# A change to a kernel

A Trainium2 kernel in raw Bass. Each change is traced through the code before it is run; then its result is given, and at the end why.

## The inputs

From the reference program:

~~~python
D_MODEL = 2048
BATCH = 1
SEQ = 256
DEPTH = 1
DIFF_HEADS = 8
DIFF_D = 64
NSA_HEADS = 8
NSA_KV = 2
NSA_GROUP = NSA_HEADS // NSA_KV
NSA_DK = 128
NSA_DV = 128
CMP_LEN = 32
CMP_STRIDE = 16
CMP_HIDDEN = 256
SLC_LEN = 64
SLC_TOPK = 16
WINDOW = 512
N_BUCKETS = 32
MAX_DISTANCE = 128
D_FF = 5632
CONV_W = 3
Q_BLOCK = 128
EPS = 1e-6
NEG = -1e30
FORCE = 1e30
TINY = 1e-30
DIFF_QK = DIFF_HEADS * 2 * DIFF_D
DIFF_V = DIFF_HEADS * 2 * DIFF_D
NSA_Q = NSA_HEADS * NSA_DK
NSA_K = NSA_KV * NSA_DK
NSA_V = NSA_KV * NSA_DV
N_GATES = NSA_HEADS * 3
SPLIT_SIZES = (DIFF_QK, DIFF_QK, DIFF_V, NSA_Q, NSA_K, NSA_V, NSA_K, NSA_V, NSA_K, NSA_V, N_GATES)
IN_COLS = 2 * DIFF_QK + DIFF_V + NSA_Q + 3 * (NSA_K + NSA_V) + N_GATES
MIX_WIDTH = DIFF_HEADS * 2 * DIFF_D + NSA_HEADS * NSA_DV
N_MIXERS = 2
N_A_LAYERS = (DEPTH + N_MIXERS - 1) // N_MIXERS
N_B_LAYERS = DEPTH // N_MIXERS
HGRN_EXPAND = 128
HGRN_HEADS = D_MODEL // HGRN_EXPAND
HGRN_KEY_DIM = HGRN_HEADS * HGRN_EXPAND
def setup_inputs(seed=0):
    out = dict(first_inputs(seed))
    for name, value in second_inputs(seed + 1).items():
        if name != "x":
            out[name + "_2"] = value
    return out
def setup_inputs(seed=0):
    import zlib
    import numpy as np
    out = dict(_drawn_inputs(seed))
    spreads = {}
    factors = {'lambda_q2': 51.384,
     'cmp_pos_k': 8.0,
     'conv_b': 5.499,
     'hgrn_gnorm_2': 16.437,
     'norm_pre_mix_2': 3.585,
     'norm_post_mix_2': 4.931,
     'norm_pre_ffn_2': 4.331,
     'norm_post_ffn_2': 23.139}
    for name, (base, spread) in spreads.items():
        noise = np.random.default_rng([zlib.crc32(name.encode()), seed]).standard_normal(out[name].shape)
        drawn = base * np.exp(spread * noise) if base else spread * noise
        out[name] = __import__('jax').numpy.asarray(drawn.astype(out[name].dtype))
    for name, factor in factors.items():
        out[name] = (out[name] * factor).astype(out[name].dtype)
    return out
~~~

## The kernel

This version passes the check below. Parts that the changes do not touch are left out, as marked.

~~~python
import math
from contextlib import ExitStack
import concourse.bass as bass
from concourse import mybir
ALU = mybir.AluOpType
ACT = mybir.ActivationFunctionType
F32 = mybir.dt.float32
F32R = mybir.dt.float32r
U8 = mybir.dt.uint8
AX = mybir.AxisListType
P = 128
S = 256
NT = S // P
D = 2048
KT = D // P
GC = 512
CK = 2
RING = 4
CPG = KT // CK
F = 5632
FT = F // P
DCH = FT // CK
# ... lines 23 to 29 left out
DV, KC, VC, KS, VS, KW, VW = 2048, 4096, 4352, 4608, 4864, 5120, 5376
G0 = 5632
NGATE = 24
IN1 = G0 // GC
CMP_L, CMP_STRIDE, HID = 32, 16, 256
NC_ = (S - CMP_L) // CMP_STRIDE + 1
NCG = NSA_KV * NC_
CMP_LPC = CK * GC // HID
# ... lines 38 to 43 left out
HGRP = 5
HCH = HGRP * CPG
# ... lines 46 to 49 left out
T_KC, T_VC, T_DQ, T_DK, T_NQ, T_KS, T_KW = 0, 2, 4, 12, 20, 28, 30
def bass_two_blocks(nc, T):
    with ExitStack() as ctx:
        def sb(name, shape, dt=F32, where=ctx):
            return where.enter_context(nc.sbuf_tensor(name, shape, dt))
        made = {}
        def sem(name):
            if name not in made:
                made[name] = ctx.enter_context(nc.semaphore(name))
            return made[name]
# ... lines 60 to 63 left out
        ident = sb("ident", [P, P])
        gains = sb("gains", [P, 4, KT])
# ... lines 66 to 106 left out
        mix1 = ptok
# ... lines 108 to 115 left out
            gbo1 = sb("gbo1", [P, D], where=r)
        with ExitStack() as r:
            mix2 = sb("mix2", [P, NT, D], where=r)
            gbo2 = sb("gbo2", [P, D], where=r)
# ... lines 120 to 140 left out
        with ExitStack() as r:
            ahi = sb("ahi", [P, KT, S], F32R, r)
            alo = sb("alo", [P, KT, S], F32R, r)
# ... lines 144 to 151 left out
        with ExitStack() as r:
            gbd = sb("gbd", [P, D], where=r)
        acc = [ctx.enter_context(nc.psum_tensor(f"acc{i}", [P, NT, GC], F32)) for i in range(2)]
        tp = [ctx.enter_context(nc.psum_tensor(f"tp{i}", [P, 4, S], F32)) for i in range(2)]
# ... lines 156 to 168 left out
        def load(sp, n, s, src, kk=CK):
# ... lines 170 to 172 left out
            sp.dma_start(dst, src).then_inc(landed[s], 16)
        def split_hi(act, n, s, turn):
# ... lines 175 to 177 left out
            act.activation(whi[:, s, :], raw[:, s, :], ACT.Copy).then_inc(hi_done, 1)
# ... lines 179 to 182 left out
        def products(pe, n, s, out, xhi, xlo, k0, nk, ready=None):
            pe.wait_ge(lo_done, n + 1)
            for k in range(CK):
                kt = k0 + k
                if ready:
                    pe.wait_ge(sem("pre_lo"), lo_ready(ready, kt))
                c = slice(k * GC, (k + 1) * GC)
                for t in range(NT):
# ... lines 191 to 193 left out
                    mm = pe.matmul(out[:, t, :], xl, whi[:, s, c], start=False, stop=(kt == nk - 1))
            mm.then_inc(chunk_used, 1)
# ... lines 196 to 198 left out
        def s_hi(act, ph, i, per, c):
            n = cb[ph] + c + i * per
            split_hi(act, n, c % RING, 16 * (cb[ph] // RING + c // RING + 1) + i * (16 * (per // RING)))
        def s_lo(dve, ph, i, per, c):
            split_lo(dve, cb[ph] + c + i * per, c % RING)
        def s_load(sp, ph, i, per, c, src, kk=CK):
            load(sp, cb[ph] + c + i * per, c % RING, src, kk)
        def w_tile(w, k0, col):
            return w[k0 * P:(k0 + CK) * P, bass.ds(col, GC)].rearrange("(k p) c -> p k c", p=P)
# ... lines 208 to 233 stand in the diff
                    i = dve.tensor_tensor(alo[:, kt, :], turned, hi, ALU.subtract)
                else:
# ... lines 236 to 241 stand in the diff
                if t:
                    act.wait_ge(sem(f"{ph}_sq"), 1)
# ... lines 244 to 247 left out
        def sumsq_dve(dve, ph, k):
            dve.wait_ge(sem(f"{ph}_sq"), NT)
            dve.tensor_scalar(rstd[:, k, :], rstd[:, k, :], 1.0 / D, EPS, ALU.mult, ALU.add)\
               .then_inc(sem(f"{ph}_ms"), 1)
            dve.wait_ge(sem(f"{ph}_root"), 1)
            dve.reciprocal(rstd[:, k, :], rstd[:, k, :]).then_inc(sem(f"{ph}_rstd"), 1)
        def back_load(sp, ph, w, nch):
# ... lines 255 to 270 stand in the diff
            a = acc[(gb[ph] + gg) % 2]
            col = i * (2 * GC) + gg * GC
            for t in range(NT):
                dve.tensor_tensor(ybuf[:, t, bass.ds(col, GC)], a[:, t, :], gain_row[:, bass.ds(col, GC)],
                                  ALU.mult).then_inc(sem(f"{ph}_y"), 1)
        def back_group_act(act, ph, k, i, gg):
            act.wait_ge(sem(f"{ph}_y"), i * 4 + (2 * gg + 2))
            a = acc[(gb[ph] + gg) % 2]
            for t in range(NT):
# ... lines 280 to 301 stand in the diff
            dve.tensor_scalar(prs[:, k, :], prs[:, k, :], 1.0 / D, EPS, ALU.mult, ALU.add)\
               .then_inc(sem(f"{ph}_pms"), 1)
# ... lines 304 to 315 stand in the diff
            return wait
        BODY = 2 * CPG
        def up_load(sp, ph, w):
            def body(i):
                for c in range(BODY):
# ... lines 321 to 327 stand in the diff
                    for t in range(NT):
                        mm = pe.transpose(tp[half][:, k, t * P:(t + 1) * P], utok[half][:, t, k * P:(k + 1) * P],
                                          ident[:, :])
                mm.then_inc(sem(f"{ph}_uturned{half}"), 1)
            def body(i, first):
# ... lines 333 to 338 stand in the diff
                        turn(i - 1, 1)
                    if c == CPG + 1:
                        turn(i, 0)
            body(0, True)
# ... lines 343 to 349 stand in the diff
                for t in range(NT):
                    m = act.activation(utok[half][:, t, :], acc[(gb[ph] + half) % 2][:, t, :], ACT.Copy,
                                       scale=rstd[:, 2 * b + 1, t:t + 1])
                m.then_inc(group_free, 1)
            def centre(i, half):
                act.wait_ge(sem(f"{ph}_uturned{half}"), i + 1)
                act.wait_ge(sem(f"{ph}_hid"), i + 1)
                for k in range(4):
                    ct = i * 4 + (half * FT + k)
                    act.activation(cv[half][:, k, :], tp[half][:, k, :], ACT.Identity,
                                   bias=taps[:, b, 3, bass.ds(ct, 1)],
                                   scale=taps[:, b, 2 - b, bass.ds(ct, 1)]).then_inc(sem(f"{ph}_centre{half}"), 1)
            def nonlinear(i):
                act.wait_ge(sem(f"{ph}_conv0"), i * 8 + 8)
# ... lines 364 to 376 stand in the diff
                    if c == CPG + 3:
                        if first:
                            act.wait_ge(sem(f"{ph}_rstd"), 1)
                        evacuate(i, 0)
                    if c == CPG + 5:
                        centre(i, 0)
            body(0, True)
# ... lines 384 to 392 stand in the diff
                for j, (tap, d) in enumerate((((1, 1), (0, 2)), ((0, 1), (2, -1)))[b]):
                    if j:
                        dve.wait_ge(sem(f"{ph}_conv{half}"), i * 8 + 4)
                    o = slice(d, S) if d > 0 else slice(0, S + d)
                    u = slice(0, S - d) if d > 0 else slice(-d, S)
                    for k in range(4):
                        ct = i * 4 + (half * FT + k)
                        dve.scalar_tensor_tensor(out=cv[half][:, k, o], in0=tp[half][:, k, u],
# ... lines 401 to 409 stand in the diff
                    if c == CPG + 6:
                        convolve(i, 0)
# ... lines 412 to 417 stand in the diff
            with pool.Fori(0, FG) as i:
                pool.wait_ge(sem(f"{ph}_nl"), i + 1)
# ... lines 420 to 439 left out
        def setup_act(act):
            for name, j, r in ROWS:
                src = T[name].rearrange("a (r c) -> (a r) c", c=P) if "norm" in name else T[name][0]
                act.dma_start(pst[r:r + src.shape[0], j, :], src).then_inc(par_in, 16)
# ... lines 444 to 450 left out
        def setup_pool(pool):
            pool.memset(ident[:, :], 0.0).then_inc(sem("ident"), 1)
            pool.wait_ge(sem("ident"), 1)
            pool.memset(tabaug[N_BUCKETS:N_BUCKETS + 1, :], NEG).then_inc(sem("ident"), 1)
            pool.wait_ge(sem("ident"), 2)
            pool.affine_select(out=ident[:, :], in_=ident[:, :], compare_op=ALU.not_equal, fill=1.0, base=0,
                               pattern=[[-1, P]], channel_multiplier=1).then_inc(sem("ident"), 1)
# ... lines 458 to 473 left out
        def setup_pe(pe):
            pe.wait_ge(sem("ident"), 3)
            pe.wait_ge(par_in, N_PAR)
            for j in range(8):
                n = P if j == 0 else 2 * FT
                mm = pe.transpose(acc[0][:, j // 4, j % 4 * P:j % 4 * P + n], pst[0:n, j, :], ident[0:n, 0:n])
            mm.then_inc(sem("par_turned"), 1)
            pe.matmul(acc[1][0:16, 0, 0:TOEP], tabaug[:, :], onehot[:, :], start=True, stop=True)\
              .then_inc(sem("toep_sum"), 1)
        def setup_dve(dve):
            dve.memset(taps[:, 1, 3, :], 0.0)
            dve.wait_ge(sem("ident"), 3)
# ... lines 486 to 491 left out
            dve.tensor_copy(gains[:, :, :].rearrange("p a k -> p (a k)"), a[:, 0, 0:4 * KT]).then_inc(sem("par_ok"), 1)
            dve.tensor_copy(posT[:, :, :].rearrange("p a k -> p (a k)"), a[:, 0, 4 * KT:P]).then_inc(sem("par_ok"), 1)
# ... lines 494 to 496 left out
        def in1_load(sp):
            w = T["w_in"][0]
            def body(i):
                for c in range(BODY):
                    s_load(sp, "in1", i, BODY, c, w_tile(w, CK * (c % CPG), i * (2 * GC) + c // CPG * GC))
            body(0)
            with sp.Fori(1, IN1 // 2) as i:
                body(i)
            for c in range(CPG):
                s_load(sp, "in1", IN1 // 2, BODY, c, w_tile(w, CK * c, (IN1 - 1) * GC))
        def in1_pe(pe):
            pe.wait_ge(sem("par_ok"), 9)
            pe.wait_ge(sem("toep"), 1)
# ... lines 510 to 515 stand in the diff
            half(0, 1)
            with pe.Fori(1, IN1 // 2) as i:
# ... lines 518 to 520 left out
            for c in range(CPG):
                products(pe, cb["in1"] + c + IN1 // 2 * BODY, c % RING, acc[0], ahi, alo, CK * c, KT)
# ... lines 523 to 525 left out
            for t in range(NT):
                mm = pe.matmul(tp[0][:, 2 * t, 0:NGATE], gsum[:, t * P:(t + 1) * P], gfold[:, :], start=True, stop=True)
            mm.then_inc(sem("gate_fold"), 1)
        def gate_sums(pe):
            pe.wait_ge(sem("wg_lo"), 1)
            pe.wait_ge(sem("fold"), 2)
            for kt in range(KT):
                both, hi = wghl[:, kt, :, :].rearrange("p a c -> p (a c)"), wghl[:, kt, 0, :]
                one = (tp[0][0:2 * NGATE, 0, :], both, ahi[:, kt, :])
                two = (tp[0][0:NGATE, 0, :], hi, alo[:, kt, :])
                for j, (o, w, a) in enumerate((two, one) if kt == KT - 1 else (one, two)):
                    mm = pe.matmul(o, w, a, start=(kt == 0 and j == 0), stop=(kt == KT - 1 and j == 1))
            mm.then_inc(sem("gate_sum"), 1)
# ... lines 539 to 546 stand in the diff
                    m = act.activation(ptok[:, t, bass.ds(i * (2 * GC) + h * GC, GC)], acc[h][:, t, :], ACT.Copy,
# ... lines 548 to 556 stand in the diff
                        act.wait_ge(sem("in1_rstd"), 1)
                    if not first and c == 3:
                        evacuate(i - 1, 1)
                    if c == CPG + 3:
                        evacuate(i, 0)
            body(0, True)
            with act.Fori(1, IN1 // 2) as i:
                body(i, False)
            for c in range(CPG):
                s_hi(act, "in1", IN1 // 2, BODY, c)
# ... lines 567 to 569 left out
            act.activation(gsum[:, :], tp[0][0:2 * NGATE, 0, :], ACT.Copy).then_inc(sem("gate_sb"), 1)
            evacuate(IN1 // 2, 0)
            act.wait_ge(sem("gate_fold"), 1)
            for t in range(NT):
                act.activation(gate[:, t, :], tp[0][:, 2 * t, 0:NGATE], ACT.Sigmoid, scale=rstd[:, 0, t:t + 1])\
                   .then_inc(sem("gate"), 1)
# ... lines 576 to 586 stand in the diff
                           .then_inc(sem("wg_lo"), 1)
                        dve.wait_ge(mix_in, N_MIX)
                        dve.tensor_tensor(lam4[:, 0:3:2, :], lam4[:, 0:3:2, :], lam4[:, 1:4:2, :], ALU.mult)\
                           .then_inc(sem("lam_sum"), 1)
                        dve.wait_ge(sem("lam_sum"), 1)
                        dve.tensor_reduce(lamv[:, 0:2], lam4[:, 0:3:2, :], AX.X, ALU.add).then_inc(sem("lam_sum"), 1)
                        dve.tensor_scalar(sub[:, :], sub[:, :], 1.0 - LAM_INIT, None, ALU.mult).then_inc(sem("sub"), 1)
            body(0, True)
            with dve.Fori(1, IN1 // 2) as i:
                body(i, False)
            for c in range(CPG):
                s_lo(dve, "in1", IN1 // 2, BODY, c)
            dve.wait_ge(sem("lam_exp"), 1)
            dve.scalar_tensor_tensor(out=lamv[:, 4:5], in0=lamv[:, 3:4], scalar=-LAM_INIT, in1=lamv[:, 2:3],
                                     op0=ALU.add, op1=ALU.subtract).then_inc(sem("nlam"), 1)
# ... lines 602 to 609 left out
        def m1_load(sp):
            for a, name in enumerate(("cmp_k_w1", "cmp_v_w1")):
                for c in range(CMP_CH):
                    src = T[name][0][c * CMP_LPC * P:(c + 1) * CMP_LPC * P, :].rearrange("(k p) c -> p k c", p=P)
                    s_load(sp, CA, 0, 0, a * CMP_CH + c, src, CMP_LPC)
        def m1_pe(pe):
            pe.wait_ge(group_free, IN1)
            for b in range(8):
# ... lines 618 to 621 left out
                for k in range(4):
                    for t in range(NT):
                        c = TURN[4 * b + k]
                        mm = pe.transpose(tp[(b + 1) % 2][:, k, t * P:(t + 1) * P], ptok[:, t, c:c + P], ident[:, :])
                mm.then_inc(sem("m1_turned"), 1)
            pe.wait_ge(sem("m1_turn_read0"), 4)
            pe.wait_ge(sem("m1_turn_read1"), 4)
            def hidden(c):
# ... lines 630 to 634 left out
                for k in range(CMP_LPC):
# ... lines 636 to 640 left out
                    for j, (o, b_, w) in enumerate((two, one) if l == CMP_L - 1 else (one, two)):
                        mm = pe.matmul(o, b_, w, start=(l == 0 and j == 0), stop=(l == CMP_L - 1 and j == 1))
                mm.then_inc(chunk_used, 1)
            def compress(u):
# ... lines 645 to 647 left out
                if u == 9:
# ... lines 649 to 653 left out
                    mm.then_inc(sem("cmp_fold"), 1)
                if u == 11:
# ... lines 656 to 663 left out
                    mm.then_inc(sem("cmp_kv"), 1)
                if u in (13, 14):
# ... lines 666 to 671 left out
                    mm.then_inc(sem("cmp_sc"), 1)
            def scores(u):
# ... lines 674 to 685 left out
                mm.then_inc(sem("m1_sc"), 1)
            def flat(u):
                return tp[u % 2][:, :, :].rearrange("p k t -> p (k t)")
            def turn(u):
# ... lines 690 to 695 left out
                for m in range(1 if u < 16 else 2):
                    for kt in range(nk // P):
                        c = m * nk + kt * P
                        mm = pe.transpose(flat(u)[:, c:c + P], prb[u % 2][:, m, kt * P:(kt + 1) * P], ident[:, :])
                if u >= 16:
                    mm = pe.transpose(flat(u)[0:NC_, 2 * nk:2 * nk + P], pc[:, qt, h, :], ident[:, :])
                mm.then_inc(sem("m1_turned"), 1)
            def weighted(u):
# ... lines 704 to 707 left out
                if u < 16:
                    for kt in range(nk // P):
                        mm = pe.matmul(o, t[:, kt * P:(kt + 1) * P], ptok[:, kt, DV + h * P:DV + (h + 1) * P],
                                       start=(kt == 0), stop=(kt == nk // P - 1))
                else:
# ... lines 713 to 718 left out
                    mm = pe.matmul(o, t[0:NC_, 2 * nk:2 * nk + P], vcmp[:, g, :], start=False, stop=True)
                mm.then_inc(sem("m1_pv"), 1)
# ... lines 721 to 730 left out
        def m1_act(act):
            act.wait_ge(sem("skew_out"), 16)
            for b in range(0, 8, 2):
                act.wait_ge(sem("m1_turned"), b + 1)
                act.activation(qkT[:, 4 * b:4 * b + 4, :], tp[1][:, :, :], ACT.Copy).then_inc(sem("m1_turn_read0"), 1)
            for a in range(2):
                act.wait_ge(sem("blk"), 4 * a + 4)
                act.activation(blkhl[:, a, :, 0, :], blk[:, a, :, :], ACT.Copy).then_inc(sem("blk_hi"), 1)
            s_hi(act, CA, 0, 0, 0)
            s_hi(act, CA, 0, 0, 1)
            def compress(u):
                if u == 7:
                    act.wait_ge(chunk_used, cb[CA] + 2 * CMP_CH)
                    for a in range(2):
                        act.activation(csum[:, a, :], cps[a][0:2 * NCG, 0:HID], ACT.Copy).then_inc(sem("cmp_sum"), 1)
# ... lines 746 to 750 left out
                if u == 11:
                    act.wait_ge(sem("cmp_kv"), 1)
# ... lines 753 to 758 stand in the diff
            def flat(u):
                return tp[u % 2][:, :, :].rearrange("p k t -> p (k t)")
# ... lines 761 to 805 left out
        def m1_dve(dve):
            dve.wait_ge(sem("skew_out"), 16)
            for b in range(8):
                if b % 2:
                    dve.wait_ge(sem("m1_turned"), b + 1)
                    dve.tensor_copy(qkT[:, 4 * b:4 * b + 4, :], tp[0][:, :, :]).then_inc(sem("m1_turn_read1"), 1)
                if b == 3:
                    dve.wait_ge(sem("m1_turn_read0"), 1)
                    for a in range(2):
                        for g in range(NSA_KV):
                            for lh in range(2):
                                l0 = lh * CMP_STRIDE
                                t = qkT[:, (T_KC, T_VC)[a] + g, l0:l0 + 1]
                                dve.tensor_tensor(
                                    blk[:, a, l0:l0 + CMP_STRIDE, g * NC_:(g + 1) * NC_],
                                    strided(t, [[1, CMP_STRIDE], [CMP_STRIDE, NC_]]),
                                    strided(posT[:, a, l0:l0 + 1], [[1, CMP_STRIDE], [0, NC_]]), ALU.add)\
# ... lines 823 to 828 left out
            s_lo(dve, CA, 0, 0, 0)
            s_lo(dve, CA, 0, 0, 1)
            w_ = pc[:, :, :, :].rearrange("p n h c -> p (n h) c")
            st = [pcs[:, j, :, :].rearrange("p n h -> p (n h)") for j in range(4)]
# ... lines 833 to 838 stand in the diff
                        s_ = cps[1][:, qt * NSA_H * NC_:(qt + 1) * NSA_H * NC_].rearrange("p (h c) -> p h c", h=NSA_H)
                        dve.scalar_tensor_tensor(out=pc[:, qt, :, :], in0=s_, scalar=P ** -0.5,
                                                 in1=bcast(cmask[:, 1, qt, :], 1, NSA_H), op0=ALU.mult, op1=ALU.add)\
# ... lines 842 to 846 left out
                if u == 15:
# ... lines 848 to 852 left out
                    dve.tensor_reduce(st[1], w_, AX.X, ALU.add).then_inc(sem("pc_st"), 1)
# ... lines 854 to 866 left out
            def soft(u):
# ... lines 868 to 872 left out
                dve.scalar_tensor_tensor(out=scb[u % 2][:, :, 0:nk],
# ... lines 874 to 876 left out
                                         op0=ALU.mult, op1=ALU.add).then_inc(sem("m1_sb"), 1)
# ... lines 878 to 880 left out
            def weights(u):
# ... lines 882 to 886 left out
                if u < 16:
# ... lines 888 to 891 left out
                    dve.scalar_tensor_tensor(out=p[:, 0, 0:nk], in0=p[:, 1, 0:nk], scalar=cof[:, u, 1:2],
                                             in1=p[:, 0, 0:nk], op0=ALU.mult, op1=ALU.add).then_inc(sem("m1_p"), 1)
# ... lines 894 to 931 left out
        H2 = "in2"
# ... lines 933 to 941 left out
        def m2_pe(pe):
            def turn(i, j):
                pe.wait_ge(group_free, gb[H2] + j + 1 + i * HGRP)
                if j:
                    pe.wait_ge(sem("m2_t_read"), i * 3 + j)
                for k in range(HPG):
                    for t in range(NT):
                        mm = pe.transpose(tp[0][:, k, t * P:(t + 1) * P], stg[:, j, t, k * P:(k + 1) * P], ident[:, :])
                mm.then_inc(sem("m2_turned"), 1)
            def step(i, s):
# ... lines 952 to 958 left out
                if s < 7:
                    for hd in range(HPG):
                        for t in range(NT):
                            for j in range(4):
                                jt = j ^ 1 if s == 6 else j
                                c = (hd * NT + t) * 32
                                mm = pe.matmul(small(s)[32 * j:32 * j + 32, c:c + 32],
                                               k[:, hd, t * P + 32 * j:t * P + 32 * j + 32],
                                               q[:, hd, t * P + 32 * jt:t * P + 32 * jt + 32], start=True, stop=True)
                elif s == 7:
                    for hd in range(HPG):
                        for t in range(NT):
                            for a in range(2):
                                c = (hd * NT + t) * 64
                                mm = pe.matmul(small(s)[64 * a:64 * a + 64, c:c + 64],
# ... lines 974 to 976 left out
                else:
                    for hd in range(HPG):
                        for t in range(NT):
                            c = (hd * NT + t) * P
                            mm = pe.matmul(small(s)[:, c:c + P], k[:, hd, t * P:(t + 1) * P],
                                           q[:, hd, (1 - t) * P:(2 - t) * P], start=True, stop=True)
                mm.then_inc(sem("m2_step"), 1)
            def outs(i):
                pe.wait_ge(sem("m2_at"), i + 1)
                o = small(N_STEP - 1)
                for t in range(NT):
                    for hd in range(HPG):
                        c = (t * HPG + hd) * P
                        for s in range(NT):
                            mm = pe.matmul(o[:, c:c + P], at[:, hd, s, t * P:(t + 1) * P],
                                           vt[:, s, hd * P:(hd + 1) * P], start=(s == 0), stop=(s == NT - 1))
                mm.then_inc(sem("m2_pv"), 1)
            def body(i, first):
                for c in range(HCH):
                    if c == 0:
# ... lines 997 to 1002 stand in the diff
                        turn(i, c // CPG - 1)
                    if c == 31:
                        step(i, 0)
                    if c in (31, 34, 37):
                        step(i, 1 + (c - 31) // 3)
                    if not first and c in (0, 3, 6, 9, 12):
                        step(i - 1, 4 + c // 3)
                    if not first and c == 15:
                        outs(i - 1)
            body(0, True)
            with pe.Fori(1, HJ) as i:
                body(i, False)
# ... lines 1015 to 1017 left out
        def m2_act(act):
            def full(i, g):
                act.wait_ge(chunk_used, cb[H2] + CPG * (g + 1) + i * HCH)
            def evacuate(i, g):
                full(i, g)
                for t in range(NT):
                    dst = sgm[:, t, :] if g in (0, 4) else vt[:, t, :] if g == 3 else stg[:, g, t, :]
                    m = act.activation(dst, acc[g % 2][:, t, :], ACT.Copy if g == 3 else ACT.Sigmoid,
                                       scale=rstd[:, 2, t:t + 1])
# ... lines 1027 to 1053 left out
            def diagonal(i):
                act.wait_ge(sem("m2_lev1"), i * 4 + 3)
                for j in range(4):
                    r = slice(32 * j, 32 * j + 32)
                    act.activation(strided(at[r, 0, 0, 32 * j:32 * j + 1], [[NT * S, HPG], [S + P, NT], [1, 32]]),
                                   ad[r, :, :, :], ACT.Copy)
# ... lines 1060 to 1063 left out
            def tail(i, c):
# ... lines 1065 to 1068 left out
                if c in (8, 11, 14):
                    level(i, 6 + (c - 8) // 3)
# ... lines 1071 to 1079 stand in the diff
                        tail(i - 1, c)
                    if c in (11, 19, 27, 35):
                        evacuate(i, (c - 11) // 8)
                    if c in (12, 20, 28):
                        turned(i, (c - 12) // 8, first)
# ... lines 1085 to 1090 stand in the diff
            act.activation(hrs[:, :, :], hsq[:, :, :], ACT.Sqrt).then_inc(sem("h_root"), 1)
        def m2_dve(dve):
# ... lines 1093 to 1105 left out
            def decay(i, s):
                if s >= 2:
                    dve.wait_ge(sem("m2_step"), i * N_STEP + s - 1)
                if s == 0:
                    dve.wait_ge(sem("m2_t_read"), i * 3 + 3)
                    dve.tensor_tensor(kd[0][:, :, :], kf[:, :, :], kb[:, :, :], ALU.add).then_inc(sem("m2_dec"), 1)
# ... lines 1112 to 1145 left out
            def level(i, s):
# ... lines 1147 to 1158 left out
                dve.tensor_tensor(a, a, lpick[:, :, :], ALU.add).then_inc(sem(f"m2_lev{s % 2}"), 1)
# ... lines 1160 to 1167 left out
            def tail(i, c):
                if c == 1:
                    silu(i, 4, gs)
                if c == 5:
                    dve.wait_ge(group_free, gb[H2] + HGRP + i * HGRP)
# ... lines 1173 to 1177 left out
                    level(i, 4 + c // 3)
                if c == 17:
# ... lines 1180 to 1188 stand in the diff
                    if not first:
                        tail(i - 1, c)
                    if c == 11:
                        silu(i, 0, stg[:, 0, :, :])
                    if c in (20, 28):
                        keys(i, 1 + (c - 20) // 8)
                    if c == 29:
                        decay(i, 0)
                    if c in (29, 32, 35, 38):
                        decay(i, 1 + (c - 29) // 3)
                    if c == 33:
                        level(i, 0)
                    if c in (34, 37):
                        level(i, 1 + (c - 34) // 3)
                    if c == 39:
                        level(i, 3)
# ... lines 1205 to 1210 stand in the diff
            dve.tensor_scalar(hsq[:, :, :], hsq[:, :, :], 1.0 / P, EPS, ALU.mult, ALU.add).then_inc(sem("h_ms"), 1)
# ... lines 1212 to 1222 stand in the diff
            pe.wait_ge(sem(f"x_in{q}"), 16)
        def gain_load(pool, ph, dst, name):
# ... lines 1225 to 1227 left out
        def _(sp):
# ... lines 1229 to 1231 left out
            back_load(sp, "out1", T["w_out"][0], CPG)
            up_load(sp, "up1", T["w_up"][0])
            back_load(sp, "down1", T["w_down"][0], DCH)
# ... lines 1235 to 1244 left out
        def _(pool):
            setup_pool(pool)
            pool.wait_ge(sem("m1_o"), UNITS)
            gain_load(pool, "out1", gbo1, "post_mix_norm")
            up_pool(pool, "up1")
            pool.wait_ge(chunk_used, cb["down1"])
            gain_load(pool, "down1", gbd, "post_ffn_norm")
# ... lines 1252 to 1254 left out
            gain_load(pool, "out2", gbo2, "norm_post_mix_2")
            up_pool(pool, "up2")
            pool.wait_ge(chunk_used, cb["down2"])
            gain_load(pool, "down2", gbd, "norm_post_ffn_2")
# ... lines 1259 to 1313 stand in the diff
        "hgrn_gnorm_2", "ffn_w_in_2", "ffn_w_conv_2", "ffn_w_out_2", "norm_pre_mix_2", "norm_post_mix_2",
        "norm_pre_ffn_2", "norm_post_ffn_2"]
# ... lines 1316 to 1351 left out
~~~

## The check

Each version is built for the chip and then run in the instruction-level simulator with its race detector on. The run must end, and the outputs must be finite and agree with the reference within bounds. A version can fail by a data race, a semaphore race, a deadlock, NaN or inf, wrong values, a read of memory that it has not written, or a refusal by the build. The simulator fills memory that was never written with NaN and refuses most reads of bytes that still belong to an earlier tile.

## Change 1, to the kernel above

~~~diff
--- before.py
+++ after.py
@@ -208,26 +208,25 @@
         PRE = ("in1", "out1", "up1", "in2", "out2", "up2")
         def lo_ready(ph, kt):
             return KT * PRE.index(ph) + kt + 1
-        def pre_pe(pe, ph, src, ready):
-            for q in range(4):
-                ready(pe, q)
-                if q >= 2:
-                    pe.wait_ge(sem("pre_lo"), lo_ready(ph, 4 * q - 5))
-                for k in range(4):
-                    for t in range(NT):
-                        c = (4 * q + k) * P
-                        mm = pe.transpose(tp[q % 2][:, k, t * P:(t + 1) * P], src[:, t, c:c + P], ident[:, :])
-                mm.then_inc(sem("pre_turned"), 1)
-        def pre_act(act, ph, gain):
-            for q in range(4):
-                act.wait_ge(sem("pre_turned"), 4 * PRE.index(ph) + q + 1)
-                for k in range(4):
-                    kt = 4 * q + k
-                    act.activation(ahi[:, kt, :], tp[q % 2][:, k, :], ACT.Copy,
-                                   scale=1.0 if gain is None else gains[:, gain, kt:kt + 1])\
-                       .then_inc(sem("pre_hi"), 1)
-        def pre_dve(dve, ph, gain):
-            for kt in range(KT):
+        LEAD = 3
+        def pre_pe(pe, ph, q, src, ready):
+            ready(pe, q)
+            if q >= 2:
+                pe.wait_ge(sem("pre_lo"), lo_ready(ph, 4 * q - 5))
+            for k in range(4):
+                for t in range(NT):
+                    c = (4 * q + k) * P
+                    mm = pe.transpose(tp[q % 2][:, k, t * P:(t + 1) * P], src[:, t, c:c + P], ident[:, :])
+            mm.then_inc(sem("pre_turned"), 1)
+        def pre_act(act, ph, q, gain):
+            act.wait_ge(sem("pre_turned"), 4 * PRE.index(ph) + q + 1)
+            for k in range(4):
+                kt = 4 * q + k
+                act.activation(ahi[:, kt, :], tp[q % 2][:, k, :], ACT.Copy,
+                               scale=1.0 if gain is None else gains[:, gain, kt:kt + 1])\
+                   .then_inc(sem("pre_hi"), 1)
+        def pre_dve(dve, ph, q, gain):
+            for kt in range(4 * q, 4 * q + 4):
                 dve.wait_ge(sem("pre_hi"), lo_ready(ph, kt | 1))
                 turned, hi = tp[kt // 4 % 2][:, kt % 4, :], ahi[:, kt, :].bitcast(F32)
                 if gain is None:
@@ -236,6 +235,25 @@
                     i = dve.scalar_tensor_tensor(out=alo[:, kt, :], in0=turned, scalar=gains[:, gain, kt:kt + 1],
                                                  in1=hi, op0=ALU.mult, op1=ALU.subtract)
                 i.then_inc(sem("pre_lo"), 1)
+        def lead_pe(pe, ph, c, src, ready):
+            for q in {0: (0, 1), 2: (2,), 4: (3,)}.get(c, ()):
+                pre_pe(pe, ph, q, src, ready)
+        def lead_act(act, ph, c, gain):
+            for q in {3: (0, 1), 5: (2,), 7: (3,)}.get(c, ()):
+                pre_act(act, ph, q, gain)
+        def lead_dve(dve, ph, c, gain, source):
+            if c == 3:
+                source(0)
+                source(1)
+                pre_dve(dve, ph, 0, gain)
+                source(2)
+                pre_dve(dve, ph, 1, gain)
+            if c == 4:
+                source(3)
+            if c == 5:
+                pre_dve(dve, ph, 2, gain)
+            if c == 7:
+                pre_dve(dve, ph, 3, gain)
         def sumsq_act(act, ph, k, x_sem, x_count):
             act.wait_ge(x_sem, x_count)
             for t in range(NT):
@@ -255,16 +273,24 @@
             with sp.Fori(0, 2) as i:
                 for c in range(2 * nch):
                     s_load(sp, ph, i, 2 * nch, c, w_tile(w, CK * (c % nch), i * (2 * GC) + c // nch * GC))
-        def back_pe(pe, ph, xhi, xlo, nch, ready, ready_count, last_count=None):
-            pe.wait_ge(ready, ready_count)
-            with pe.Fori(0, 2) as i:
+        def back_pe(pe, ph, xhi, xlo, nch, ready=None, ready_count=None, last_count=None, src=None, src_ready=None):
+            def body(i, first):
                 for c in range(2 * nch):
                     if c % nch == 0:
                         group(pe, gb[ph] + c // nch + 2 * i)
+                    if first:
+                        lead_pe(pe, ph, c, src, src_ready)
                     if last_count and CK * c == 4 * (FG - 1):
                         pe.wait_ge(ready, last_count)
                     products(pe, cb[ph] + c + i * (2 * nch), c % RING, acc[(gb[ph] + c // nch) % 2],
-                             xhi, xlo, CK * (c % nch), CK * nch)
+                             xhi, xlo, CK * (c % nch), CK * nch, ph if first and c < nch else None)
+            if src is None:
+                pe.wait_ge(ready, ready_count)
+                with pe.Fori(0, 2) as i:
+                    body(i, False)
+            else:
+                body(0, True)
+                body(1, False)
         def back_group_dve(dve, ph, i, gg, nch, gain_row):
             dve.wait_ge(sem(f"{ph}_gain"), 16)
             dve.wait_ge(chunk_used, cb[ph] + (gg + 1) * nch + i * (2 * nch))
@@ -280,22 +306,38 @@
                 m = act.activation(a[:, t, :], a[:, t, :], ACT.Square,
                                    accum_out=psq[:, k, t, bass.ds(i * 2 + gg, 1)])
             m.then_inc(group_free, 1)
-        def back_act(act, ph, k, nch):
-            with act.Fori(0, 2) as i:
-                for c in range(2 * nch):
+        def back_act(act, ph, k, nch, first_too=False, lead=LEAD):
+            def body(i, first):
+                for c in range(lead, 2 * nch + lead):
+                    if first:
+                        lead_act(act, ph, c, None)
                     s_hi(act, ph, i, 2 * nch, c)
                     if c == nch + 3:
                         back_group_act(act, ph, k, i, 0)
                 back_group_act(act, ph, k, i, 1)
+            if first_too:
+                body(0, True)
+                body(1, False)
+            else:
+                with act.Fori(0, 2) as i:
+                    body(i, False)
             act.wait_ge(sem(f"{ph}_pms"), 2)
             act.activation(prs[:, k, :], prs[:, k, :], ACT.Sqrt).then_inc(sem(f"{ph}_proot"), 1)
-        def back_dve(dve, ph, k, nch, gain_row):
-            with dve.Fori(0, 2) as i:
-                for c in range(2 * nch):
+        def back_dve(dve, ph, k, nch, gain_row, source=None, lead=LEAD):
+            def body(i, first):
+                for c in range(lead, 2 * nch + lead):
+                    if first:
+                        lead_dve(dve, ph, c, None, source)
                     s_lo(dve, ph, i, 2 * nch, c)
                     if c == nch + 3:
                         back_group_dve(dve, ph, i, 0, nch, gain_row)
                 back_group_dve(dve, ph, i, 1, nch, gain_row)
+            if source:
+                body(0, True)
+                body(1, False)
+            else:
+                with dve.Fori(0, 2) as i:
+                    body(i, False)
             dve.wait_ge(group_free, gb[ph] + NG)
             dve.tensor_reduce(prs[:, k, :], psq[:, k, :, :], AX.X, ALU.add).then_inc(sem(f"{ph}_pms"), 1)
             dve.wait_ge(sem(f"{ph}_pms"), 1)
@@ -304,12 +346,14 @@
             dve.wait_ge(sem(f"{ph}_proot"), 1)
             dve.reciprocal(prs[:, k, :], prs[:, k, :]).then_inc(sem(f"{ph}_prs"), 1)
             dve.wait_ge(sem(f"{ph}_prs"), 1)
-            for q in range(4):
+        def add_rows(dve, ph, k):
+            def add(q):
                 c = slice(q * GC, (q + 1) * GC)
                 for t in range(NT):
                     dve.scalar_tensor_tensor(out=x[:, t, c], in0=ybuf[:, t, c], scalar=prs[:, k, t:t + 1],
                                              in1=x[:, t, c], op0=ALU.mult, op1=ALU.add)\
                        .then_inc(sem(f"{ph}_x"), 1)
+            return add
         def x_ready(ph):
             def wait(e, q):
                 e.wait_ge(sem(f"{ph}_x"), 2 * q + 2)
@@ -321,7 +365,7 @@
                     s_load(sp, ph, i, BODY, c, w_tile(w, CK * (c % CPG), i * GC + c // CPG * F))
             with sp.Fori(0, FG) as i:
                 body(i)
-        def up_pe(pe, ph):
+        def up_pe(pe, ph, src_ready):
             def turn(i, half):
                 pe.wait_ge(group_free, gb[ph] + half + 1 + i * 2)
                 for k in range(4):
@@ -333,6 +377,8 @@
                 for c in range(BODY):
                     if c % CPG == 0:
                         group(pe, gb[ph] + c // CPG + i * 2)
+                    if first:
+                        lead_pe(pe, ph, c, x, src_ready)
                     products(pe, cb[ph] + c + i * BODY, c % RING, acc[(gb[ph] + c // CPG) % 2], ahi, alo,
                              CK * (c % CPG), KT, ph if first and c < CPG else None)
                     if c == 1 and not first:
@@ -343,7 +389,7 @@
             with pe.Fori(1, FG) as i:
                 body(i, False)
             turn(FG - 1, 1)
-        def up_act(act, ph, b, x_sem, x_count):
+        def up_act(act, ph, b, x_sem, x_count, down_lead=LEAD):
             cv = (cvg, cvu)
             def evacuate(i, half):
                 act.wait_ge(chunk_used, cb[ph] + CPG * (half + 1) + i * BODY)
@@ -364,13 +410,15 @@
                 act.activation(cvg[:, :, :], cvg[:, :, :], ACT.Silu if b else ACT.Gelu_apprx_tanh)\
                    .then_inc(sem(f"{ph}_nl"), 1)
             def body(i, first):
-                for c in range(BODY):
+                for c in range(LEAD if first else 0, BODY):
+                    if first:
+                        lead_act(act, ph, c, 2 * b + 1)
                     s_hi(act, ph, i, BODY, c)
                     if c == 0 and not first:
                         nonlinear(i - 1)
                     if c == 3 and not first:
                         evacuate(i - 1, 1)
-                    if c == 3 and first:
+                    if c == 7 and first:
                         sumsq_act(act, ph, 2 * b + 1, x_sem, x_count)
                     if c == 5 and not first:
                         centre(i - 1, 1)
@@ -384,9 +432,11 @@
             with act.Fori(1, FG) as i:
                 body(i, False)
             nonlinear(FG - 1)
+            for c in range(down_lead):
+                s_hi(act, f"down{b + 1}", 0, 0, c)
             evacuate(FG - 1, 1)
             centre(FG - 1, 1)
-        def up_dve(dve, ph, b):
+        def up_dve(dve, ph, b, source, down_lead=LEAD):
             cv = (cvg, cvu)
             def convolve(i, half):
                 dve.wait_ge(sem(f"{ph}_centre{half}"), i * 4 + 4)
@@ -401,9 +451,11 @@
                                                  scalar=taps[:, b, tap, bass.ds(ct, 1)], in1=cv[half][:, k, o],
                                                  op0=ALU.mult, op1=ALU.add).then_inc(sem(f"{ph}_conv{half}"), 1)
             def body(i, first):
-                for c in range(BODY):
+                for c in range(LEAD if first else 0, BODY):
+                    if first:
+                        lead_dve(dve, ph, c, 2 * b + 1, source)
                     s_lo(dve, ph, i, BODY, c)
-                    if c == 3 and first:
+                    if c == 8 and first:
                         sumsq_dve(dve, ph, 2 * b + 1)
                     if c == 6 and not first:
                         convolve(i - 1, 1)
@@ -412,6 +464,8 @@
             body(0, True)
             with dve.Fori(1, FG) as i:
                 body(i, False)
+            for c in range(down_lead):
+                s_lo(dve, f"down{b + 1}", 0, 0, c)
             convolve(FG - 1, 1)
         def up_pool(pool, ph):
             pool.memset(prime[:, :], 0.0).then_inc(sem(f"{ph}_hid"), 1)
@@ -510,6 +564,8 @@
             def half(i, h, ready=None):
                 group(pe, h + i * 2)
                 for c in range(CPG):
+                    if ready:
+                        lead_pe(pe, "in1", c, x, x0_ready)
                     cc = h * CPG + c
                     products(pe, cb["in1"] + cc + i * BODY, cc % RING, acc[h], ahi, alo, CK * c, KT, ready)
             half(0, 0, "in1")
@@ -539,8 +595,9 @@
         def in1_act(act):
             act.wait_ge(sem("toep_sum"), 1)
             act.activation(toep[:, :], acc[1][0:16, 0, 0:TOEP], ACT.Copy).then_inc(sem("toep"), 1)
+            for c in range(LEAD):
+                s_hi(act, "in1", 0, 0, c)
             act.wait_ge(sem("par_ok"), 1)
-            pre_act(act, "in1", 0)
             def evacuate(i, h):
                 act.wait_ge(chunk_used, cb["in1"] + CPG * (h + 1) + i * BODY)
                 for t in range(NT):
@@ -548,9 +605,11 @@
                                        scale=rstd[:, 0, t:t + 1])
                 m.then_inc(group_free, 1)
             def body(i, first):
-                for c in range(BODY):
+                for c in range(LEAD if first else 0, BODY):
+                    if first:
+                        lead_act(act, "in1", c, 0)
                     s_hi(act, "in1", i, BODY, c)
-                    if first and c == 3:
+                    if first and c == 7:
                         sumsq_act(act, "in1", 0, sem("x_in3"), 16)
                         act.wait_ge(mix_in, N_MIX)
                         act.activation(wghl[:, :, 0, :], wg[:, :, :], ACT.Copy).then_inc(sem("wg_hi"), 1)
@@ -576,11 +635,14 @@
             act.wait_ge(sem("lam_sum"), 2)
             act.activation(lamv[:, 2:4], lamv[:, 0:2], ACT.Exp).then_inc(sem("lam_exp"), 1)
         def in1_dve(dve):
-            pre_dve(dve, "in1", 0)
+            for c in range(LEAD):
+                s_lo(dve, "in1", 0, 0, c)
             def body(i, first):
-                for c in range(BODY):
+                for c in range(LEAD if first else 0, BODY):
+                    if first:
+                        lead_dve(dve, "in1", c, 0, lambda q: None)
                     s_lo(dve, "in1", i, BODY, c)
-                    if first and c == 3:
+                    if first and c == 8:
                         sumsq_dve(dve, "in1", 0)
                         dve.wait_ge(sem("wg_hi"), 1)
                         dve.tensor_tensor(wghl[:, :, 1, :], wg[:, :, :], wghl[:, :, 0, :].bitcast(F32), ALU.subtract)\
@@ -753,6 +815,8 @@
                     act.activation(kcmpT[:, :], cps[0][:, 2 * P:2 * P + NCG], ACT.Copy).then_inc(sem("cmp_kv_ok"), 1)
                     act.activation(vcmp[:, :, :].rearrange("p g c -> p (g c)"), cps[0][0:NC_, 0:2 * P], ACT.Copy)\
                        .then_inc(sem("cmp_kv_ok"), 1)
+                if 16 <= u < 16 + LEAD:
+                    s_hi(act, "out1", 0, 0, u - 16)
                 if u == 14:
                     act.wait_ge(sem("pc_sub"), 1)
                     act.activation(pc[:, :, :, :], pc[:, :, :, :], ACT.Exp).then_inc(sem("pc_exp"), 1)
@@ -833,6 +897,8 @@
             def wide(a):
                 return bcast(a, 2, NC_)
             def compress(u):
+                if 16 <= u < 16 + LEAD:
+                    s_lo(dve, "out1", 0, 0, u - 16)
                 if u == 14:
                     dve.wait_ge(sem("cmp_sc"), NT)
                     for qt in range(NT):
@@ -997,6 +1063,8 @@
                         pe.wait_ge(group_free, gb[H2] + i * HGRP)
                     elif c % CPG == 0:
                         group(pe, gb[H2] + c // CPG + i * HGRP)
+                    if first:
+                        lead_pe(pe, H2, c, x, x_ready("down1"))
                     products(pe, cb[H2] + c + i * HCH, c % RING, acc[c // CPG % 2], ahi, alo, CK * (c % CPG), KT,
                              "in2" if first and c < CPG else None)
                     if c in (10, 18, 26):
@@ -1071,9 +1139,11 @@
                 if c == 17:
                     squares(i)
             def body(i, first):
-                for c in range(HCH):
+                for c in range(LEAD if first else 0, HCH):
+                    if first:
+                        lead_act(act, H2, c, 2)
                     s_hi(act, H2, i, HCH, c)
-                    if c == 3 and first:
+                    if c == 7 and first:
                         sumsq_act(act, "in2", 2, sem("down1_x"), 8)
                         act.wait_ge(sem("in2_rstd"), 1)
                     if not first:
@@ -1085,6 +1155,8 @@
             body(0, True)
             with act.Fori(1, HJ) as i:
                 body(i, False)
+            for c in range(LEAD):
+                s_hi(act, "out2", 0, 0, c)
             for c in range(18):
                 tail(HJ - 1, c)
             act.wait_ge(sem("h_ms"), 1)
@@ -1180,9 +1252,11 @@
                     dve.wait_ge(sem("m2_gs"), i + 1)
                     outputs(i)
             def body(i, first):
-                for c in range(HCH):
+                for c in range(LEAD if first else 0, HCH):
+                    if first:
+                        lead_dve(dve, H2, c, 2, add_rows(dve, "down1", 1))
                     s_lo(dve, H2, i, HCH, c)
-                    if c == 3 and first:
+                    if c == 8 and first:
                         sumsq_dve(dve, "in2", 2)
                         dve.wait_ge(sem("in2_rstd"), 1)
                         dve.wait_ge(sem("m2_gn"), 32)
@@ -1205,6 +1279,8 @@
             body(0, True)
             with dve.Fori(1, HJ) as i:
                 body(i, False)
+            for c in range(LEAD):
+                s_lo(dve, "out2", 0, 0, c)
             for c in range(18):
                 tail(HJ - 1, c)
             dve.wait_ge(sem("m2_o"), HJ)
@@ -1212,11 +1288,13 @@
             dve.wait_ge(sem("h_root"), 1)
             dve.reciprocal(hrs[:, :, :], hrs[:, :, :]).then_inc(sem("h_rs"), 1)
             dve.wait_ge(sem("h_rs"), 1)
-            for q in range(4):
+        def norm_heads(dve):
+            def norm(q):
                 for t in range(NT):
                     o = mix2[:, t, q * GC:(q + 1) * GC].rearrange("p (h c) -> p h c", c=P)
                     dve.tensor_tensor(o, o, bcast(hrs[:, t, q * HPG:(q + 1) * HPG], 2, P), ALU.mult)\
                        .then_inc(sem("m2_mix"), 1)
+            return norm
         def mix2_ready(pe, q):
             pe.wait_ge(sem("m2_mix"), 2 * q + 2)
         def x0_ready(pe, q):
@@ -1259,55 +1337,41 @@
         @block.tensor
         def _(pe):
             setup_pe(pe)
-            pre_pe(pe, "in1", x, x0_ready)
             in1_pe(pe)
             m1_pe(pe)
-            pre_pe(pe, "out1", mix1, mix1_ready)
-            back_pe(pe, "out1", ahi, alo, CPG, sem("pre_lo"), lo_ready("out1", KT - 1))
-            pre_pe(pe, "up1", x, x_ready("out1"))
-            up_pe(pe, "up1")
+            back_pe(pe, "out1", ahi, alo, CPG, src=mix1, src_ready=mix1_ready)
+            up_pe(pe, "up1", x_ready("out1"))
             back_pe(pe, "down1", hhi, hlo, DCH, sem("up1_hid"), FG, FG + 1)
-            pre_pe(pe, "in2", x, x_ready("down1"))
             m2_pe(pe)
-            pre_pe(pe, "out2", mix2, mix2_ready)
-            back_pe(pe, "out2", ahi, alo, CPG, sem("pre_lo"), lo_ready("out2", KT - 1))
-            pre_pe(pe, "up2", x, x_ready("out2"))
-            up_pe(pe, "up2")
+            back_pe(pe, "out2", ahi, alo, CPG, src=mix2, src_ready=mix2_ready)
+            up_pe(pe, "up2", x_ready("out2"))
             back_pe(pe, "down2", hhi, hlo, DCH, sem("up2_hid"), FG, FG + 1)
         @block.scalar
         def _(act):
             setup_act(act)
             in1_act(act)
             m1_act(act)
-            pre_act(act, "out1", None)
-            back_act(act, "out1", 0, CPG)
-            pre_act(act, "up1", 1)
+            back_act(act, "out1", 0, CPG, first_too=True)
             up_act(act, "up1", 0, sem("out1_x"), 8)
             back_act(act, "down1", 1, DCH)
-            pre_act(act, "in2", 2)
             m2_act(act)
-            pre_act(act, "out2", None)
-            back_act(act, "out2", 2, CPG)
-            pre_act(act, "up2", 3)
-            up_act(act, "up2", 1, sem("out2_x"), 8)
-            back_act(act, "down2", 3, DCH)
+            back_act(act, "out2", 2, CPG, first_too=True)
+            up_act(act, "up2", 1, sem("out2_x"), 8, down_lead=0)
+            back_act(act, "down2", 3, DCH, lead=0)
         @block.vector
         def _(dve):
             setup_dve(dve)
             in1_dve(dve)
             m1_dve(dve)
-            pre_dve(dve, "out1", None)
-            back_dve(dve, "out1", 0, CPG, gbo1)
-            pre_dve(dve, "up1", 1)
-            up_dve(dve, "up1", 0)
+            back_dve(dve, "out1", 0, CPG, gbo1, source=lambda q: None)
+            up_dve(dve, "up1", 0, add_rows(dve, "out1", 0))
             back_dve(dve, "down1", 1, DCH, gbd)
-            pre_dve(dve, "in2", 2)
             m2_dve(dve)
-            pre_dve(dve, "out2", None)
-            back_dve(dve, "out2", 2, CPG, gbo2)
-            pre_dve(dve, "up2", 3)
-            up_dve(dve, "up2", 1)
-            back_dve(dve, "down2", 3, DCH, gbd)
+            back_dve(dve, "out2", 2, CPG, gbo2, source=norm_heads(dve))
+            up_dve(dve, "up2", 1, add_rows(dve, "out2", 2), down_lead=0)
+            back_dve(dve, "down2", 3, DCH, gbd, lead=0)
+            for q in range(4):
+                add_rows(dve, "down2", 3)(q)
 _INS = ["x", "pre_mix_norm", "w_in", "lambda_q1", "lambda_k1", "lambda_q2", "lambda_k2", "diff_subln", "cmp_pos_k",
         "cmp_pos_v", "cmp_k_w1", "cmp_k_w2", "cmp_v_w1", "cmp_v_w2", "rel_bias", "w_out", "post_mix_norm",
         "pre_ffn_norm", "w_up", "conv_w", "conv_b", "w_down", "post_ffn_norm", "hgrn_w_in_2", "hgrn_w_out_2",
~~~

### Trace

1. The hunks, in order.
 - `pre_pe`, `pre_act` and `pre_dve` become one-q functions over `tp[q % 2]`, `ahi`, `alo`, `pre_turned`, `pre_hi` and `pre_lo`; `LEAD = 3`.
 - New `lead_pe`, `lead_act` and `lead_dve` place q by chunk: PE at c 0, 2, 4; ACT at 3, 5, 7; DVE at 3, 4, 5, 7.
 - `back_pe`, `back_act` and `back_dve` gain a first body, and the last two a range shifted by `lead`. `add_rows` becomes a per-q closure over `x`.
 - `up_*`: the lead calls go in, sumsq moves from c 3/3 to c 7 (ACT) and c 8 (DVE), and a tail splits three down chunks.
 - `in1_*`: three splits first, the leads inside the body, sumsq at 7/8.
 - `m1`: three out1 splits at u 16 to 18.
 - `m2`: leads, sumsq at 7/8, three out2 splits. `norm_heads` becomes a closure.
 - The engine blocks drop the separate pre passes.

2. Chunk numbering. `back_act` runs c from 3 to 2*nch+2 per trip. For out1 (nch 8, per 16), i=0 covers 3..18 and i=1 covers 19..34; 32..34 are up1's chunks 0..2. Then `up_act` begins at LEAD. Down1 (per 88) ends on in2's 0..2, and m2 starts at 3. In2 ends with out2's three, m1 with out1's three, and up1 with down1's three. For the last pair `down_lead=0` and `lead=0`, so down2 splits 0..175 itself. Each chunk is split once, on both engines. Slots are c % 4 and the per values printed divide by 4, so `landed` turns stay consistent.

3. Is PE's lead order free of a cycle with ACT and DVE? PE at c=0 transposes q0 and q1, and products(0) needs `pre_lo` for kt 0 and 1. ACT at c=3 does `pre_act` 0 and 1 before `s_hi(3)`; DVE at c=3 does sources 0 and 1, q0, source 2, q1. PE at c=2 needs `lo_ready(ph, 3)`, a count of 4 within the phase, met by q0. PE at c=4 needs 8 and source(3), which DVE runs at c=4 before `s_lo(4)`. Products(4) needs kt 8 and 9, made by ACT and DVE at c=5. Products(6) needs kt 12 and 13, made at c=7. Slot reuse at ACT c=4 concerns chunk 0, which PE can finish by then. No cycle lies in the lead calls alone.

4. The `tp` banks between q values: q2 overwrites `tp[0]` only after q0's lo (`lo_ready(ph, 4 * q - 5)`), and lo follows hi through `dve.wait_ge(sem("pre_hi"), lo_ready(ph, kt | 1))`. `ahi` from the previous phase is overwritten only after `pre_turned`, which follows PE's earlier matmuls; the TensorE page of the Trainium skill has matmuls complete in program order. This holds.

5. The moved sumsq in in1. On ACT, after the change:
 `s_hi(act, "in1", i, BODY, c)`, then `if first and c == 7:` with `sumsq_act(...)`, `act.wait_ge(mix_in, N_MIX)`, the `wghl` activation, and then the line just after the hunk, `act.wait_ge(sem("in1_rstd"), 1)`. The hunk header (old 548, 9 lines) ends at old line 556, and that wait is the next printed line, 557. It is indented inside the same `if`, so ACT stops at c=7 until `in1_rstd` is 1.

6. Who raises `in1_rstd`? In `sumsq_dve`: `dve.reciprocal(rstd[:, k, :], rstd[:, k, :]).then_inc(sem(f"{ph}_rstd"), 1)`. DVE now calls it under `if first and c == 8`, and the line above it in that iteration is `s_lo(dve, "in1", i, BODY, c)` with c=8. DVE must therefore finish the lo split of chunk 8 before it reaches `sumsq_dve`.

7. Does `s_lo(8)` need ACT's `s_hi(8)`? The wait in `split_lo` is among the left-out lines. The printed lines still settle the order: for the weight splits `products` waits only `lo_done` (`pe.wait_ge(lo_done, n + 1)`) and then reads `whi[:, s, c]`, written by ACT with `.then_inc(hi_done, 1)`. The lo half is what the hi rounding leaves, so it has to follow hi of the same chunk, and only through `hi_done` can `lo_done` cover `whi`. So lo of chunk 8 waits for hi of chunk 8.

8. Where is hi of chunk 8 issued? ACT's loop reaches c=8 only after the c=7 block. The three early splits are chunks 0..2, and c=3..7 add up to chunk 7. `hi_done` stands at 8, while chunk 8 (cb of in1 taken as 0, since in1 passes bare `h + i * 2` for its groups) needs 9.

9. The cycle: ACT at c=7 waits `in1_rstd` >= 1; DVE waits at `s_lo(8)` for hi of chunk 8; that hi sits behind ACT's wait. Could another increment release either? `in1_rstd` has only the `sumsq_dve` line in the printed code, and `hi_done` only `split_hi`. Engine instruction streams are in order, so neither can pass its wait. Before the change both sides were at c=3: ACT did `s_hi(3)` then sumsq, DVE `s_lo(3)` then sumsq, and no such loop existed.

10. PE does not break it: it uses chunks 0..7 at most (lo up to 7 is done) and then stops at chunk 8 for `lo_done`. This body is unrolled Python (`body(0, True)`), so it is met on every schedule, in the first group pair of the kernel.

11. The same shape recurs in m2: ACT has `if c == 7 and first:`, `sumsq_act(act, "in2", ...)`, `act.wait_ge(sem("in2_rstd"), 1)`, while DVE runs `s_lo(8)` before `sumsq_dve`. In up, whether `sumsq_act` itself waits for `ms` is in left-out lines; its printed `rstd` wait is at c = CPG + 3, after chunk 8's hi.

12. Other places, briefly. PE's `par_ok` and `toep` waits now precede the in1 transposes; `toep` is raised by ACT before its early splits, and the printed `par_ok` increments come from `setup_dve`, before `in1_dve`. The m1 splits at u >= 16 follow ACT's `chunk_used` wait at u == 7 for all compression chunks, so slots 0..2 are free. The last residual, `add_rows(dve, "down2", 3)(q)`, still runs for q 0..3 after `back_dve`. No earlier fault appears.

13. Weighing: the in1 cycle is certain and comes first; the m2 one is never reached. No race or wrong value is seen ahead of it. The forecast is that ACT and DVE stop at chunks 7 and 8 of in1, and the run ends in a deadlock.

Verdict before the run: it deadlocks (chance of passing: 3 in 100).

### Result

The version deadlocked.

~~~text
DeadlockException: Deadlock detected!
simulate(): machine quiescent with 54 timeline(s) still parked — deadlock:
  core 0 I-11266: parked on SemWait { wait: SyncWait { sync_type: semaphore, id: 104, ant_name: Some("hi_done"), wait_mode: sem_ge_imm, wait_value: Some(9), wait_reg: None }, receive_overhead_ns: 7 }
  core 0 I-1898: parked on SemWait { wait: SyncWait { sync_type: semaphore, id: 120, ant_name: Some("m1_o"), wait_mode: sem_ge_imm, wait_value: Some(32), wait_reg: None }, receive_overhead_ns: 8 }
  core 0 I-2143: parked on SemWait { wait: SyncWait { sync_type: semaphore, id: 105, ant_name: Some("lo_done"), wait_mode: sem_ge_imm, wait_value: Some(9), wait_reg: None }, receive_overhead_ns: 29 }
[cut]
~~~

## Trying a fix

Step 9 found it: `hi_done` 9 is DVE's wait for chunk 8, `lo_done` 9 is PE's, and `m1_o` 32 is Pool waiting downstream. ACT's `in1_rstd` line is past the cut. `sumsq_dve` must run at chunk 7; step 11's in2 twin and up move too.

~~~diff
--- before.py
+++ after.py
@@ -456,5 +456,5 @@
                         lead_dve(dve, ph, c, 2 * b + 1, source)
                     s_lo(dve, ph, i, BODY, c)
-                    if c == 8 and first:
+                    if c == 7 and first:
                         sumsq_dve(dve, ph, 2 * b + 1)
                     if c == 6 and not first:
@@ -643,5 +643,5 @@
                         lead_dve(dve, "in1", c, 0, lambda q: None)
                     s_lo(dve, "in1", i, BODY, c)
-                    if first and c == 8:
+                    if first and c == 7:
                         sumsq_dve(dve, "in1", 0)
                         dve.wait_ge(sem("wg_hi"), 1)
@@ -1257,5 +1257,5 @@
                         lead_dve(dve, H2, c, 2, add_rows(dve, "down1", 1))
                     s_lo(dve, H2, i, HCH, c)
-                    if c == 8 and first:
+                    if c == 7 and first:
                         sumsq_dve(dve, "in2", 2)
                         dve.wait_ge(sem("in2_rstd"), 1)
~~~

Both engines now meet at chunk 7: DVE needs only `hi_done` 8 before `sumsq_dve`, and ACT has issued that split before it waits for `in1_rstd`. The sources up to q 3 are done by chunk 4, so `out1_x` 8 and `down1_x` 8 are reachable. The remaining risk is a fault that the early stop hid, likely in the left-out `compress` calls at u 16 to 18 or in a buffer shared across phases. Chance of passing: 73 in 100.

The patched version passed the check.

The patched version passed, so no fault hid in the `compress` calls or shared buffers, as far as the check sees; it was not run on a chip. It cures the fault and keeps the leads. The in2 and up edits were not tested alone. "DVE needs only `hi_done` 8" is false: `pre_dve` at chunk 7 also waits for `pre_hi` 16 in in1. "`sumsq_dve` must run at chunk 7" is too strict: with ACT's side moved to chunk 8 as well, the rule below would also be met, though that was not run. That ACT parks at the `in1_rstd` line was a guess; see below.

## Why change 1 failed

The rule comes from the code: DVE must not place its side of the exchange behind a lo split whose hi split ACT issues only after its own side. The same chunk on both sides, each side after its own split, is enough for this rule, and the 3 on both sides protected these lines before the change.

ACT likely stops earlier than its `in1_rstd` line, on in1's `ms` inside `sumsq_act`, in left-out lines; the cycle is the same.

A chip would hang too: the Trainium skill's hang page lists unsatisfiable semaphore waits as a cause.

The trace in hindsight. The forecast was right, and steps 5 to 9 decided it.

Step 2 is false twice. "Down1 (per 88)": FT is 44 and DCH is 22, so `2 * nch` is 44 per trip, 88 over both trips. "down2 splits 0..175 itself": it splits 0..87. Neither touches the finding.

Step 7 inferred the wait in the left-out `split_lo`, and step 10 the stop of PE at chunk 8; the message bears both out.

Step 11's m2 cycle was not reached by the failing run; the patched version removes it by its in2 edit. Its doubt about up rested on left-out lines and stays unsettled, though the patched version aligns that pair as well.

To carry over. When a two-engine exchange is moved inside software-pipelined loops, check that neither side puts it behind a chunk whose input the other side issues only after the exchange; here 7 against 8 closed a cycle.
